# A change to a kernel

A Trainium2 kernel in Tile for eight cores. Each change is traced through the code before it is run; then its result is given, and at the end why.

## The inputs

From the reference program:

~~~python
D_MODEL = 2048
BATCH = 1
SEQ = 256
DEPTH = 1
CHUNK = 64
EPS = 1e-6
M_WIDTH = D_MODEL // 2
M_HEADS = 4
M_HEAD_DIM = M_WIDTH // M_HEADS
CONV_WIDTH = 4
S_WIDTH = D_MODEL // 4
S_GROUP = 16
S_GROUPS = S_WIDTH // S_GROUP
S_STATE = 64
STEP_MIN = 1e-3
STEP_MAX = 1e-1
N_BRANCH = 2
IN_COLS = 2 * M_WIDTH + S_WIDTH + N_BRANCH * D_MODEL
FFN_HIDDEN = ((-(-8 * D_MODEL // 3) + 255) // 256) * 256
kernel_name = 'hybrid_mlstm_s5_gated_block'
_first_inputs = setup_float32
_narrow_inputs = setup_float32
~~~

The reference program's inputs, by name, type and shape, before any split over the cores:

~~~text
x: bfloat16 [1, 256, 2048]
norm_mix_g: bfloat16 [1, 2048]
w_in: bfloat16 [1, 2048, 6656]
conv_w: bfloat16 [1, 4, 1024]
conv_b: bfloat16 [1, 1024]
w_q: bfloat16 [1, 4, 256, 256]
w_k: bfloat16 [1, 4, 256, 256]
w_v: bfloat16 [1, 4, 256, 256]
w_if: bfloat16 [1, 3072, 8]
b_if: bfloat16 [1, 8]
mh_norm_g: bfloat16 [1, 1024]
skip: bfloat16 [1, 1024]
w_up_m: bfloat16 [1, 1024, 2048]
s5_a_re: bfloat16 [1, 32, 64]
s5_a_im: bfloat16 [1, 32, 64]
s5_log_step: bfloat16 [1, 32]
s5_b_re: bfloat16 [1, 32, 64, 16]
s5_b_im: bfloat16 [1, 32, 64, 16]
s5_c_re: bfloat16 [1, 32, 16, 64]
s5_c_im: bfloat16 [1, 32, 16, 64]
s5_d: bfloat16 [1, 512]
w_glu: bfloat16 [1, 512, 512]
b_glu: bfloat16 [1, 512]
w_up_s: bfloat16 [1, 512, 2048]
b_gate: bfloat16 [1, 4096]
w_out: bfloat16 [1, 2048, 2048]
norm_ffn_g: bfloat16 [1, 2048]
w_ffn_gate: bfloat16 [1, 2048, 5632]
w_ffn_up: bfloat16 [1, 2048, 5632]
w_ffn_down: bfloat16 [1, 5632, 2048]
norm_final_g: bfloat16 [2048]
~~~

## The kernel

This version passes the check below. Parts that the changes do not touch are left out, as marked.

~~~python
import math
import numpy as np
import ml_dtypes
import concourse.bass as bass
from concourse import mybir
from concourse.libnrt import PhysicalAddress, logical_to_physical_core_id
from concourse.replica_groups import get_dma_mask_from_physical
BF = mybir.dt.bfloat16
F32 = mybir.dt.float32
AF = mybir.ActivationFunctionType
OP = mybir.AluOpType
ALL8 = ("core_a", "core_b", "hbm")
HEAD = ("core_a", "core_b")
EPS = 1e-6
MAGIC = 12582912.0
def input_shard_spec():
    return {
        "conv_w": (None, None, HEAD),
        "conv_b": (None, HEAD),
        "w_q": (None, HEAD, None, None),
        "w_k": (None, HEAD, None, None),
        "w_v": (None, HEAD, None, None),
        "mh_norm_g": (None, ALL8),
        "skip": (None, ALL8),
        "w_up_m": (None, None, ALL8),
        "w_up_s": (None, None, ALL8),
        "s5_a_re": (None, ALL8, None),
        "s5_a_im": (None, ALL8, None),
        "s5_log_step": (None, ALL8),
        "s5_b_re": (None, ALL8, None, None),
        "s5_b_im": (None, ALL8, None, None),
        "s5_c_re": (None, ALL8, None, None),
        "s5_c_im": (None, ALL8, None, None),
        "s5_d": (None, ALL8),
        "w_out": (None, None, ALL8),
        "norm_ffn_g": (None, ALL8),
        "w_ffn_gate": (None, None, ALL8),
        "w_ffn_up": (None, None, ALL8),
        "w_ffn_down": (None, ALL8, None),
    }
def _consts():
    p = np.arange(128)
    r, q = p // 16, p % 16
    maskc = np.zeros((128, 2, 2, 64))
    for j in range(2):
        for i in range(2):
            g = 2 * j + i
            maskc[64 * i:64 * i + 64, 0, j, 16 * g:16 * g + 16] = 1
            maskc[64 * i:64 * i + 64, 1, j, 16 * g:16 * g + 16] = -1
    cb = np.concatenate([np.eye(128), maskc.reshape(128, 256)], axis=1)
    sel2 = (p[:, None] // 8 == p[None, :] // 8).astype(np.float64)
    cf = np.stack([p, 7 + 8 * q, 8 * q + r], axis=1)
    pc = np.zeros((8, 128, 2))
    for c in range(8):
        for s in range(8):
            for o in (0, 64):
                pc[c, o + s * 8 + c // 2, 0] = 1
                pc[c, o + s * 8 + 4 + c // 2, 1] = 1
    f = np.float32
    return cb.astype(ml_dtypes.bfloat16), cf.astype(f), sel2.astype(f), pc.astype(f)
def kernel(tc, ins, outs):
    nc = tc.nc
    out = outs[0]
    V, S, G, T, SP = nc.vector, nc.scalar, nc.gpsimd, nc.tensor, nc.sync
# ... lines 65 to 68 left out
    dpc = nc.inline_tensor(npc, name="pc_tab")
    pid = SP.partition_id()
    par = pid % 2
    hd = pid // 2
    SYNC = mybir.DependencyInfo(mybir.DependencyClass.Sync, mybir.DependencyReason.DATA)
    with (
        tc.sbuf_pool(name="sb", bufs=1) as pool,
        tc.sbuf_pool(name="ra", bufs=1) as pra,
        tc.sbuf_pool(name="rb", bufs=1) as prb_,
        tc.sbuf_pool(name="rc", bufs=1) as prc,
        tc.sbuf_pool(name="tmp", bufs=2) as tmp,
        tc.psum_pool(name="ps", bufs=8) as psp,
    ):
        places = {
            "xs": (pra, 0), "wx": (pra, 8), "xT": (pra, 16), "wg0": (pra, 24), "wg1": (pra, 32), "wop": (pra, 40), "wu": (pra, 44),
            "bu": (pra, 0), "y1": (pra, 2), "y2": (pra, 4), "zz": (pra, 6),
            "lf": (pra, 8), "Fc": (pra, 9), "av": (pra, 10), "Mx": (pra, 11), "e2": (pra, 12), "zt": (pra, 13), "om": (pra, 14), "skx": (pra, 15),
            "wfd0": (pra, 0), "wfd1": (pra, 4), "wfd2": (pra, 8), "wfd3": (pra, 12), "wfd4": (pra, 16), "wfd5": (pra, 20),
            "wf1": (pra, 24),
            "jk0": (prb_, 12), "jk1": (prb_, 14), "jk2": (prb_, 16), "jk3": (prb_, 18), "jk4": (prb_, 4), "jk5": (prb_, 6),
            "wglu": (prb_, 0), "wum": (prb_, 8), "wout": (prb_, 12),
            "hT": (prb_, 12), "db0": (prb_, 0), "db1": (prb_, 2), "db2": (prb_, 4), "db3": (prb_, 6), "gfx": (prb_, 8), "db4": (prb_, 7), "jkf0": (prb_, 10), "jkf1": (prb_, 10), "zg0": (prb_, 16), "zg1": (prb_, 18),
            "ph": (prc, 0), "gt0": (prc, 0), "gt1": (prc, 2), "scm": (prb_, 4), "z1": (prb_, 4), "qa": (prb_, 6), "sky": (prb_, 7), "rd": (prc, 2),
        }
        def sb(shape, dt, name):
            if name in places:
                p, o = places[name]
                return p.tile(shape, dt, name=name, tag=name, offset=o * 1024)
            return pool.tile(shape, dt, name=name)
        def tp(shape, dt, tag):
            return tmp.tile(shape, dt, name=tag, tag=tag)
        cnt = [0]
        def ps(shape, dt=F32):
            cnt[0] += 1
            return psp.tile(shape, dt, name="ps%d" % cnt[0], tag="b")
        def ld(out, in_, eng=None, after=None):
            d = (eng or SP).dma_start(out=out, in_=in_)
            if after is not None:
                tc.add_manual_dep(d.ins, after.ins.name, SYNC, reason="order of loads")
            return d
        with tc.manual_schedule():
            rG = sb([64, 2, 256], BF, "rG")
            rS = sb([64, 8, 256], BF, "rS")
            rM = sb([128, 8, 256], BF, "rM")
            rMg = [sb([128, 8, 2, 128], BF, "rMg%d" % t) for t in range(2)]
            rX = sb([128, 2, 8, 2, 128], BF, "rX")
            rQ = sb([8, 2, 256], BF, "rQ")
            rR = sb([128, 2, 256], BF, "rR")
            dparts = ((0, (0, 1)), (0, (2, 3)), (1, (0, 1)), (1, (2,)), (1, (3,)))
            rD = [sb([128, len(f), 512], BF, "rD%d" % j) for j, (_, f) in enumerate(dparts)]
            rE = sb([128, 8, 256], BF, "rE")
            rO = [sb([128, 8, 256], BF, "rO%d" % j) for j in range(2)]
            xs = sb([128, 2, 2048], BF, "xs")
            xv = ins["x"][0].rearrange("(tt p) d -> p tt d", p=128)
# ... lines 123 to 134 left out
            W = ins["w_in"][0].rearrange("(p k) c -> p k c", k=16)
# ... lines 136 to 158 left out
            for i in range(2):
                ld(wx[:, 8 * i:8 * i + 8, :], W[:, 8 * i:8 * i + 8, bass.ds(pid * 128, 128)])
            ld(wu[:], W[:, :, bass.ds(2048 + pid * 64, 64)])
            ld(cb[:, 128:384], dcb[:, 128:384])
            wq = sb([128, 2, 256], BF, "wq")
# ... lines 164 to 167 left out
            WIF = ins["w_if"][0]
            ld(wif[:, 0:2, :], WIF[bass.ds(hd * 256, 256), :].rearrange("(c p) g -> p c g", p=128))
            ld(wif[:, 2:4, :], WIF[bass.ds(hd * 256 + 1024, 256), :].rearrange("(c p) g -> p c g", p=128))
            ld(wif[:, 4, :], WIF[bass.ds(pid * 128 + 2048, 128), :])
            ld(bifr[:], ins["b_if"][0].rearrange("(g o) -> g o", o=1))
            ld(wop[:, 0:8, :], W[:, 0:8, bass.ds(1024 + pid * 128, 128)])
            ld(wk[:], ins["w_k"][0, 0].rearrange("(c p) e -> p c e", p=128))
            wvv = ins["w_v"][0, 0].rearrange("(c p) e -> p c e", p=128)
            ld(wv[:, :, 0:128], wvv[:, :, bass.ds(par * 128, 128)])
            ld(wv[:, :, 128:256], wvv[:, :, bass.ds(128 - par * 128, 128)])
            bgv = ins["b_gate"][0].rearrange("(b d) -> b d", b=2)
            for b in range(2):
                ld(prB[2 + 2 * b:4 + 2 * b, :], bgv[b, bass.ds(pid * 256, 256)].rearrange("(c p) -> c p", p=128))
            wglu = sb([128, 4, 512], BF, "wglu")
            wum = sb([128, 8, 256], BF, "wum")
            wus = sb([128, 4, 256], BF, "wus")
            xo = sb([128, 2, 256], BF, "xo")
            ident = cb[:, 0:128]
            maskc = cb[:, 128:384].rearrange("p (s j c) -> p s j c", s=2, j=2)
            negI = sb([128, 128], BF, "negI")
            ones = sb([128, 128], BF, "ones")
            mask = sb([128, 384], BF, "mask")
            wide = sb([128, 256], BF, "wide")
            selres = sb([128, 128], BF, "selres")
            iota = sb([128, 256], F32, "iota")
            sel2 = sb([128, 128], F32, "sel2")
            cc_cm = tc.collective(replica_groups=[list(range(8))],
                                  shared_outs=[t[:] for t in (rG, rS, rM, *rMg, rX, rQ, rR, *rD, rE, *rO)], sems=20)
            with cc_cm as cc:
                sems = iter(cc.sems)
                def exch(dst, src, dst_tile, **kw):
                    sem = next(sems)
                    inc = cc.remote_dma_broadcast_einops(dst, src, remote_sem=sem, **kw)
                    cc.wait_inc(sem, inc, acquire=[dst_tile[:]])
                epst = sb([128, 1], F32, "epst")
                hpi = sb([128, 1], F32, "hpi")
                zero = sb([128, 1], F32, "zero")
                onec = sb([128, 1], F32, "onec")
                lne = sb([128, 1], F32, "lne")
                forty = sb([128, 1], F32, "forty")
                tiny = sb([128, 1], F32, "tiny")
                wz = sb([128, 512], BF, "wz")
                xm = sb([128, 2, 260], BF, "xm")
                V.memset(wz[:], 0.0)
                pair = (V.partition_id() // 2) * 2
                pidG = G.partition_id()
                parG = pidG % 2
                for t, v in ((epst, EPS), (hpi, math.pi / 2), (zero, 0.0), (onec, 1.0), (lne, math.log(EPS)), (forty, 40.0), (tiny, 1e-18)):
                    V.memset(t[:], v)
                V.memset(xm[:, :, 0:4], 0.0)
                V.memset(ones[:], 1.0)
                V.tensor_tensor_scan(out=iota[:], data0=onec[:].to_broadcast([128, 256]), data1=onec[:].to_broadcast([128, 256]), initial=-1.0,
                                     op0=OP.mult, op1=OP.add)
                def warm(n):
                    pw_ = ps([128, 512])
                    for _ in range(n):
                        T.matmul(pw_[:, 0:256], lhsT=wz[:, 0:128], rhs=wz[:, 0:256], start=True, stop=True)
# ... lines 225 to 247 left out
                def sumsq(eng, tt, slot, o, n):
                    jk = sb([128, 1024], BF, "jk%d" % jkn[0])
                    jkn[0] += 1
                    xa = xs[:, tt, o:o + n]
                    if eng is S:
                        S.activation(jk[:, 0:n], xa, AF.Square, accum_out=ss[:, tt, slot:slot + 1])
                    else:
                        V.scalar_tensor_tensor(out=jk[:, 0:n], in0=xa, scalar=1.0, in1=xa, op0=OP.mult, op1=OP.mult, accum_out=ss[:, tt, slot:slot + 1])
                def radd(tt):
                    V.tensor_reduce(out=sst[:, tt:tt + 1], in_=ss[:, tt, :], axis=mybir.AxisListType.X, op=OP.add)
                def rnorm(tt):
                    S.activation(r1[:, tt:tt + 1], sst[:, tt:tt + 1], AF.Ln, scale=1.0 / 2048, bias=epst[:])
                    S.activation(r1[:, tt:tt + 1], r1[:, tt:tt + 1], AF.Exp, scale=-0.5)
                def mkdg(tt):
                    V.tensor_scalar(out=dg[:, tt, :], in0=ident, scalar1=r1[:, tt:tt + 1], scalar2=None, op0=OP.mult)
                xsv = xs[:].rearrange("p tt (q k) -> p tt k q", k=16)
                ptb = {}
                def xpose(tt, b):
                    pt = ps([128, 4, 128])
                    for kk in range(4):
                        T.matmul(pt[:, kk, :], lhsT=xsv[:, tt, 4 * b + kk, :], rhs=dg[:, tt, :], start=True, stop=True)
                    ptb[tt, b] = pt
                def evac_dve(tt, b):
                    V.tensor_tensor(out=xT[:, 4 * b:4 * b + 4, tt * 128:tt * 128 + 128], in0=ptb[tt, b][:],
                                    in1=gmf[:, 4 * b:4 * b + 4].unsqueeze(2).to_broadcast([128, 4, 128]), op=OP.mult)
                def evac_act(tt, b):
                    for kk in range(4):
                        k = 4 * b + kk
                        S.activation(xT[:, k, tt * 128:tt * 128 + 128], ptb[tt, b][:, kk, :], AF.Copy, scale=gmf[:, k:k + 1])
# ... lines 277 to 329 left out
                V.tensor_scalar(out=selres[:], in0=iota[:, 0:128], scalar1=cf[:, 2:3], scalar2=None, op0=OP.is_equal)
                toks = [slice(0, 128), slice(128, 256)]
                def proj(dst, w, c0, cn, ks=range(16), tok=slice(0, 256)):
                    for k in ks:
                        T.matmul(dst, lhsT=w[:, k, c0:c0 + cn], rhs=xT[:, k, tok], start=(k == 0), stop=(k == 15))
                pxm = ps([128, 256])
                proj(pxm[:], wx, 0, 128)
                xmo = sb([128, 256], BF, "xmo")
                i_xmo = S.activation(xmo[:], pxm[:], AF.Copy)
                exch(rE[:], xmo[:], rE, repeat="R p f -> S p R f")
                ld(wop[:, 8:16, :], W[:, 8:16, bass.ds(1024 + pid * 128, 128)], after=i_xmo)
                ld(prB[0:1, :], ins["mh_norm_g"][:, :])
# ... lines 342 to 346 left out
                def load_gate(b, k0, k1, after=None):
                    return ld(wg[b][:, k0:k1, :], W[:, k0:k1, bass.ds(2560 + b * 2048 + pid * 256, 256)], after=after)
                load_gate(1, 0, 8)
                load_gate(1, 8, 16)
# ... lines 351 to 382 left out
                for ri in range(2):
                    V.tensor_tensor(out=bb[:, :, ri, :], in0=sB[:, ri, :, :], in1=cfrb, op=OP.mult)
                    V.tensor_tensor(out=u1[:, :, ri, :], in0=sB[:, 1 - ri, :, :], in1=cfib, op=OP.mult)
                V.tensor_copy(xm[:, :, 4:260], rE[:, bass.ds(pair, 2), :])
                V.tensor_tensor(out=bb[:, :, 0, :], in0=bb[:, :, 0, :], in1=u1[:, :, 0, :], op=OP.subtract)
                V.tensor_tensor(out=bb[:, :, 1, :], in0=bb[:, :, 1, :], in1=u1[:, :, 1, :], op=OP.add)
                Z = sb([128, 2, 2, 64], BF, "Z")
                sC2 = sb([64, 2, 2, 64], BF, "sC2")
                G.tensor_copy(sC2[:], sC[:].unsqueeze(2).to_broadcast([64, 2, 2, 64]))
                G.tensor_copy(xo[:], xs[:, :, bass.ds(pidG * 256, 256)])
                pcg = sb([64, 256], BF, "pcg")
                for i in range(2):
# ... lines 395 to 407 left out
                BT = sb([64, 2, 2, 128], BF, "BT")
# ... lines 409 to 413 left out
                CT = sb([128, 3, 2, 64], BF, "CT")
# ... lines 415 to 442 left out
                def drive(j):
                    pbs[j] = ps([128, 2, 256])
                    for ri in range(2):
                        T.matmul(pbs[j][:, ri, :], lhsT=BT[:, j, ri, :], rhs=uT[:], start=True, stop=True)
                    S.activation(bu[:, j, :, :], pbs[j][:], AF.Copy)
                drive(0)
                pg = ps([8, 256])
                for i, s in enumerate((qT[:, 0, :], qT[:, 1, :], kT[:, 0, :], kT[:, 1, :])):
                    T.matmul(pg[:], lhsT=wifs[:, i, :], rhs=s, start=(i == 0), stop=False)
                T.matmul(pg[:], lhsT=wif[:, 4, :], rhs=vT[:], start=False, stop=True)
                gp = sb([8, 2, 256], BF, "gp")
                S.activation(gp[:, 0, :], pg[:], AF.Identity, bias=bif8[:])
# ... lines 455 to 461 left out
                i_gp = V.scalar_tensor_tensor(out=gp[:, 1, :], in0=pg[:], scalar=bif8[:], in1=gp[:, 0, :], op0=OP.add, op1=OP.subtract)
                exch(rG[:].rearrange_multi_partition("(r g) i t -> r g i t", g=8), gp[:], rG, repeat="R g i t -> S R g i t")
                V.tensor_tensor(out=y2[:, 0, :, :], in0=bu[:, 0, :, :], in1=snb[0], op=OP.mult)
                load_gate(0, 0, 8, after=i_gp)
                load_gate(0, 8, 16)
                ld(wus[:], ins["w_up_s"][0].rearrange("(r p) c -> p r c", p=128))
                ld(wglu[:], ins["w_glu"][0].rearrange("(r p) c -> p r c", p=128))
                ld(wum[:], ins["w_up_m"][0].rearrange("(r p) c -> p r c", p=128))
                wout = sb([128, 8, 2, 256], BF, "wout")
                WO = ins["w_out"][0].rearrange("(r j p) c -> p r j c", j=2, p=128)
                ld(wout[:, :, 0, :], WO[:, :, 0, :])
                pB = ps([128, 12], BF)
                T.transpose(pB[:], prB[:], ident[0:12, 0:12])
                pcB = sb([128, 12], F32, "pcB")
                pcH = sb([128, 12], F32, "pcH")
                S.activation(pcB[:], pB[:], AF.Copy)
                G.tensor_scalar(out=pcH[:], in0=pcB[:], scalar1=0.5, scalar2=None, op0=OP.mult)
                s5f = sb([64, 1], F32, "s5f")
                G.tensor_copy(s5f[:], s5d[:])
                proj(po[:], wop, 0, 128, range(8, 14))
                to = sb([128, 256], F32, "to")
                V.tensor_tensor(out=y1[:, 1, :, :], in0=bu[:, 1, :, :], in1=csb[1], op=OP.mult)
                V.tensor_tensor(out=y2[:, 1, :, :], in0=bu[:, 1, :, :], in1=snb[1], op=OP.mult)
                pzr = [None, None]
                def zrot(j):
                    pr_ = ps([128, 2, 256])
                    T.matmul(pr_[:, 0, :], lhsT=ident, rhs=y1[:, j, 0, :], start=True, stop=False)
                    T.matmul(pr_[:, 0, :], lhsT=ident, rhs=y2[:, j, 1, :], start=False, stop=True)
                    T.matmul(pr_[:, 1, :], lhsT=ident, rhs=y1[:, j, 1, :], start=True, stop=False)
                    T.matmul(pr_[:, 1, :], lhsT=negI[:], rhs=y2[:, j, 0, :], start=False, stop=True)
                    pzr[j] = pr_
                zrot(0)
                pif = [None, None]
                def gsum(i):
                    pif[i] = ps([128, 256])
                    for part in range(2):
                        T.matmul(pif[i][:], lhsT=pcg[:, 128 * i:128 * i + 128], rhs=rG[:, part, :], start=(part == 0), stop=(part == 1))
                gsum(1)
                lf = sb([128, 256], F32, "lf")
# ... lines 501 to 524 left out
                def scan(j, ri):
                    mb = mag[:, j:j + 1].to_broadcast([128, 256])
                    V.tensor_tensor_scan(out=zz[:, j, ri, :], data0=mb, data1=pzr[j][:, ri, :], initial=0.0, op0=OP.mult, op1=OP.add)
# ... lines 528 to 558 left out
                py = ps([64, 256])
                T.matmul(py[:], lhsT=CT[:, 0, 0, :], rhs=y1[:, 0, 0, :], start=True, stop=False)
                T.matmul(py[:], lhsT=CT[:, 2, 0, :], rhs=y2[:, 0, 0, :], start=False, stop=False)
                T.matmul(py[:], lhsT=CT[:, 0, 1, :], rhs=y1[:, 1, 0, :], start=False, stop=False)
                T.matmul(py[:], lhsT=CT[:, 2, 1, :], rhs=y1[:, 1, 1, :], start=False, stop=False)
                T.matmul(py[:], lhsT=CT[:, 1, 1, :], rhs=y2[:, 1, 1, :], start=False, stop=False)
                T.matmul(py[:], lhsT=CT[:, 2, 1, :], rhs=y2[:, 1, 0, :], start=False, stop=True)
                V.tensor_tensor(out=scm[:], in0=psc[:], in1=mask[:], op=OP.mult)
                dd0 = sb([128, 384], F32, "dd0")
                S.activation(dd0[:, 0:256], Mx[:], AF.Exp, scale=-1.0, bias=ac[:, 0:1])
                S.activation(dd0[:, 256:384], Mx[:, 128:256], AF.Exp, scale=-1.0, bias=ac[:, 1:2])
                e2 = sb([128, 256], F32, "e2")
                G.tensor_tensor(out=e2[:], in0=Fc[:], in1=Mx[:], op=OP.add)
                gt = [sb([128, 2, 256], F32, "gt%d" % b) for b in range(2)]
                def gate(b, c):
                    S.activation(gt[b][:, c, :], (pg0, pg1)[b][c][:], AF.Tanh, scale=0.5, bias=pcH[:, 2 + 2 * b + c:3 + 2 * b + c])
                ys = sb([64, 256], F32, "ys")
                yw = sb([64, 256], F32, "yw")
                gs = sb([64, 256], BF, "gs")
                sc = sb([128, 384], BF, "sc")
                G.tensor_scalar(out=skx[:], in0=xc[:, bass.ds(parG, 1), :].rearrange("p o t -> p (o t)"), scalar1=pcB[:, 1:2], scalar2=None, op0=OP.mult)
                G.tensor_tensor(out=skx[:], in0=to[:], in1=skx[:], op=OP.mult)
                G.memset(rO[1][:], 0.0)
                S.activation(e2[:], e2[:], AF.Exp, scale=-2.0, bias=lne[:])
                V.scalar_tensor_tensor(out=sc[:], in0=dd0[:], scalar=1.0, in1=scm[:], op0=OP.min, op1=OP.mult)
                V.scalar_tensor_tensor(out=ys[:], in0=uT[:], scalar=s5f[:], in1=py[:], op0=OP.mult, op1=OP.add)
                S.activation(yw[:], ys[:], AF.Square, scale=math.sqrt(0.044715))
                V.scalar_tensor_tensor(out=yw[:], in0=yw[:], scalar=1.0, in1=ys[:], op0=OP.add, op1=OP.mult)
                V.tensor_scalar(out=yw[:], in0=yw[:], scalar1=-26.0, scalar2=None, op0=OP.max)
                proj(pg0[0][:], wg[0], 0, 128, range(7, 12))
                pn = [ps([128, 256]) for _ in range(2)]
                pd = ps([128, 256])
                for dst, l0, l1 in ((pn[1], vs[:, 0, 128:256], vs[:, 1, 128:256]), (pn[0], vs[:, 0, 0:128], vs[:, 1, 0:128]), (pd, ones[:], ones[:])):
                    T.matmul(dst[:], lhsT=l0, rhs=sc[:, 0:256], start=True, stop=False)
                    T.matmul(dst[:, 128:256], lhsT=l1, rhs=sc[:, 256:384], start=False, stop=True)
                sq = sb([128, 2, 256], BF, "sq")
                zt = sb([128, 256], F32, "zt")
# ... lines 596 to 613 left out
                S.preload_act_table_set("silu_and_others")
                exch(rS[:], gs[:], rS, repeat="R p f -> S p R f")
                om = sb([128, 256], F32, "om")
                omb = sb([128, 256], BF, "omb")
                V.scalar_tensor_tensor(out=om[:], in0=qa[:], scalar=pcB[:, 0:1], in1=zt[:], op0=OP.mult, op1=OP.mult)
                i_om = V.tensor_tensor(out=omb[:], in0=om[:], in1=skx[:], op=OP.add)
                exch(rM[:], omb[:], rM, repeat="R p f -> S p R f")
                gate(1, 0)
                gate(0, 0)
# ... lines 623 to 625 left out
                for r in (0, 2):
                    V.tensor_copy(yr[0:64, r:r + 2, :], rS[:, 2 * r:2 * r + 4:2, :])
                    V.tensor_copy(yr[64:128, r:r + 2, :], rS[:, 2 * r + 1:2 * r + 4:2, :])
                pxo = ps([128, 2, 256], BF)
                for c in range(2):
# ... lines 631 to 640 left out
                WG = ins["w_ffn_gate"][0].rearrange("(r j p) c -> p r j c", j=2, p=128)
                WU = ins["w_ffn_up"][0].rearrange("(r j p) c -> p r j c", j=2, p=128)
                wf = [None, None]
                def load_f(j, i, g, after=None):
                    if wf[j] is None:
                        wf[j] = sb([128, 8, 1408], BF, "wf%d" % j)
                    ld(wf[j][:, 2 * i:2 * i + 2, 704 * g:704 * g + 704], (WU if g else WG)[:, 2 * i:2 * i + 2, j, :], after=after)
                ld(wout[:, :, 1, :], WO[:, :, 1, :], after=i_om)
                load_f(0, 0, 0)
# ... lines 650 to 657 left out
                i_mg = None
                for t, tok in enumerate(toks):
                    if t == 1:
                        proj(pgh[1][:], wg[0], 128, 128, range(4, 16), tok)
                    S.activation(gt[0][:, 1, tok], pgh[t][:], AF.Tanh, scale=0.5, bias=pcH[:, 3:4])
                    mg = sb([128, 2, 128], BF, "mg%d" % t)
                    pym = [ps([128, 128]) for _ in range(2)]
# ... lines 665 to 667 left out
                    for c in range(2):
                        for r in range(8):
                            T.matmul(pym[c][:], lhsT=wum[:, r, c * 128:c * 128 + 128], rhs=rM[:, r, tok], start=(r == 0), stop=(r == 7))
                    for c in range(2):
                        for r in range(4):
                            T.matmul(pys[c][:], lhsT=wus[:, r, c * 128:c * 128 + 128], rhs=yg[:, r, tok], start=(r == 0), stop=(r == 3))
                    for g, m, p in ((0, m0, pym), (1, m1, pys)):
                        for c in range(2):
                            V.scalar_tensor_tensor(out=m[:, c, :], in0=gt[g][:, c, tok], scalar=1.0, in1=p[c][:], op0=OP.add, op1=OP.mult)
                    i_mg = V.scalar_tensor_tensor(out=mg[:], in0=m1[:], scalar=0.5, in1=m0[:], op0=OP.mult, op1=OP.add)
                    exch(rMg[t][:], mg[:], rMg[t], repeat="R p c f -> S p R c f")
                load_f(0, 1, 0, after=i_mg)
                warm(8)
# ... lines 681 to 683 left out
                i_xgs = []
                for t, tok in enumerate(toks):
                    xg = sb([128, 2, 128], BF, "xg%d" % t)
                    px = [ps([128, 128]) for _ in range(2)]
                    for c in range(2):
                        for j in range(2):
                            for r in range(8):
                                T.matmul(px[c][:], lhsT=wout[:, r, j, c * 128:c * 128 + 128], rhs=rMg[t][:, r, j, :],
                                         start=(j == 0 and r == 0), stop=(j == 1 and r == 7))
                        i_xg = V.scalar_tensor_tensor(out=xg[:, c, :], in0=px[c][:], scalar=pcH[:, 6 + c:7 + c], in1=xog[:, c, tok], op0=OP.mult, op1=OP.add)
                    i_xgs.append(i_xg)
                    sem = next(sems)
                    inc = cc.remote_dma_broadcast_einops(rX[:, t], xg[:], remote_sem=sem, repeat="R p c f -> S p R c f")
                    cc.wait_inc(sem, inc, acquire=[rX[:, t]])
                    for c in range(2):
                        i_x1 = V.scalar_tensor_tensor(out=x1[:, c, tok], in0=px[c][:], scalar=0.5, in1=xoT[:, c, tok], op0=OP.mult, op1=OP.add)
                    S.activation(x1q[:, :, tok], x1[:, :, tok], AF.Square)
                pf = [ps([128, 2, 256]) for _ in range(5)] + [ps([128, 256])]
                r2 = sb([128, 256], F32, "r2")
                def ffn_mm(i, j, rs=range(8), t=None):
                    tok = slice(0, 256) if t is None else toks[t]
                    for gu, o in ((None, 640),) if i == 5 else ((0, i * 128), (1, 768 + i * 128)):
                        dst = pf[5][:, tok] if i == 5 else pf[i][:, gu, tok]
                        for r in rs:
                            rhs = rX[:, :, r, j, :] if t is None else rX[:, t, r, j, :]
                            T.matmul(dst, lhsT=wf[j][:, r, o:o + 128], rhs=rhs, start=(j == 0 and r == 0 and gu != 1 and t == 0),
                                     stop=(j == 1 and r == 7 and gu != 0))
# ... lines 711 to 732 left out
                V.tensor_tensor(out=q1[:, 1, :], in0=pq2[0:1, :], in1=q1[:, 0, :], op=OP.subtract)
                exch(rQ[:].rearrange_multi_partition("(r o) i t -> r o i t", o=1), q1[:], rQ, repeat="R o i t -> S R o i t")
                xr = sb([128, 2, 256], BF, "xr")
                i_xr = V.tensor_copy(xr[:], pxr[:])
                exch(rR[:].rearrange_multi_partition("(r q) tt f -> r q tt f", q=16), xr[:], rR,
                     rearrange="R (S q) tt f -> S R q tt f")
                load_f(1, 1, 1, after=i_xr)
                for i in (2, 3):
                    load_f(1, i, 0)
                    load_f(1, i, 1)
                WD = ins["w_ffn_down"][0]
                wfd = []
                for i in range(6):
                    n = 128 if i < 5 else 64
                    t = sb([128, 2048], BF, "wfd%d" % i)
                    ld(t[0:n, :], WD[i * 128:i * 128 + n, :])
                    if i == 5:
                        ld(t[64:128, :], WD[576:640, :])
                    wfd.append(t)
                ld(sel2[:], ds2[:])
                gf = sb([128, 256], BF, "gf")
                gfv = ins["norm_final_g"][:].rearrange("(f c) -> f c", f=8)
                for q in range(16):
                    ld(gf[8 * q:8 * q + 8, :], gfv)
                for rr in range(2, 4):
                    for i in (5, 0, 1, 2, 3, 4):
                        ffn_mm(i, 0, (2 * rr, 2 * rr + 1))
                pr2 = ps([128, 256])
                for i in range(2):
                    T.matmul(pr2[:], lhsT=ones[0:8, :], rhs=rQ[:, i, :], start=(i == 0), stop=(i == 1))
                S.activation(r2[:], pr2[:], AF.Ln, scale=1.0 / 2048, bias=epst[:])
                S.activation(r2[:], r2[:], AF.Exp, scale=-0.5)
                S.preload_act_table_set("silu_and_others")
                hT = sb([128, 6, 256], BF, "hT")
                G.memset(hT[64:128, 5, :], 0.0)
                ga = sb([128, 6, 256], BF, "ga")
                ub = sb([128, 6, 256], BF, "ub")
                for rr in range(4):
                    for i in (5, 0, 1):
                        ffn_mm(i, 1, (2 * rr, 2 * rr + 1))
                for i in (5, 0, 1, 2, 3, 4):
                    if i in (2, 3, 4):
                        ffn_mm(i, 1)
                    n = 128 if i < 5 else 64
                    gr = tp([128, 256], F32, "gr")
                    if i == 5:
                        V.tensor_tensor(out=ub[0:64, 0, :], in0=pf[5][64:128, :], in1=r2[64:128, :], op=OP.mult)
                        V.tensor_tensor(out=gr[0:64, :], in0=pf[5][0:64, :], in1=r2[0:64, :], op=OP.mult)
                    else:
                        V.tensor_tensor(out=gr[:], in0=pf[i][:, 0, :], in1=r2[:], op=OP.mult)
                        V.tensor_tensor(out=ub[64:128, i, :], in0=pf[i][0:64, 1, :], in1=r2[0:64, :], op=OP.mult)
                        V.tensor_tensor(out=ub[0:64, i + 1, :], in0=pf[i][64:128, 1, :], in1=r2[64:128, :], op=OP.mult)
                    S.activation(ga[0:n, i, :], gr[0:n, :], AF.Silu)
                    if i < 5:
                        V.tensor_tensor(out=hT[:, i, :], in0=ga[:, i, :], in1=ub[:, i, :], op=OP.mult)
                    if i == 4:
                        V.tensor_tensor(out=hT[0:64, 5, :], in0=ga[0:64, 5, :], in1=ub[0:64, 5, :], op=OP.mult)
                S.preload_act_table_set("natural_log_exp_and_others")
                ov = out[0].rearrange("(tt r q) (e f) -> tt q e r f", tt=2, r=8, e=8)
                pz2, s3, zg, r3, sqs = {}, {}, {}, {}, {}
                cols = [slice(256 * h, 256 * h + 256) for h in range(2)]
                dbs, pds = {}, {}
                def down_mm(part, k, js=range(6)):
                    tt, fcs = dparts[part]
                    if part not in dbs:
                        dbs[part] = sb([128, len(fcs), 512], BF, "db%d" % part)
                    if (part, k) not in pds:
                        pds[part, k] = [ps([128, 256]) for _ in range(2)] if part == 4 else [ps([128, 512])]
                    w = 512 // len(pds[part, k])
                    for h, pdn in enumerate(pds[part, k]):
                        for i in js:
                            o = fcs[k] * 512 + h * w
                            T.matmul(pdn[:], lhsT=hT[:, i, tt * 128:tt * 128 + 128], rhs=wfd[i][:, o:o + w], start=(i == 0), stop=(i == 5))
                def down_out(part, k):
                    db, pd_ = dbs[part], pds[part, k]
                    if part == 4:
                        S.activation(db[:, k, cols[0]], pd_[0][:], AF.Copy)
                        r = V.tensor_copy(db[:, k, cols[1]], pd_[1][:])
                    elif k == 0:
                        r = V.tensor_copy(db[:, k, :], pd_[0][:])
                    else:
                        r = S.activation(db[:, k, :], pd_[0][:], AF.Copy)
                    if k == len(dparts[part][1]) - 1:
                        exch(rD[part][:].rearrange_multi_partition("(r q) k f -> r q k f", q=16), db[:], rD[part],
                             rearrange="R (S q) k f -> S R q k f")
                    return r
                def gather(tt, fcs):
                    if tt not in pz2:
                        pz2[tt] = ps([128, 256])
                        T.matmul(pz2[tt][:], lhsT=selres[:], rhs=rR[:, tt, :], start=True, stop=False)
                    for part, (t, fs) in enumerate(dparts):
                        for k, fc in enumerate(fs):
                            if t == tt and fc in fcs:
                                for h in range(2):
                                    e = 2 * fc + h
                                    T.matmul(pz2[tt][:], lhsT=wide[:, 7 - e:135 - e], rhs=rD[part][:, k, cols[h]], start=False, stop=(e == 7))
                def stats(tt):
                    s3[tt] = sb([128, 1], F32, "s3%d" % tt)
                    jkf = sb([128, 256], F32, "jkf%d" % tt)
                    zg[tt] = sb([128, 256], F32, "zg%d" % tt)
                    S.activation(jkf[:], pz2[tt][:], AF.Square, accum_out=s3[tt][:])
                    V.tensor_tensor(out=zg[tt][:], in0=pz2[tt][:], in1=gf[:], op=OP.mult)
                def scale(tt):
                    ps3 = ps([128, 1])
                    T.matmul(ps3[:], lhsT=sel2[:], rhs=s3[tt][:], start=True, stop=True)
                    r3[tt] = sb([128, 1], F32, "r3%d" % tt)
                    S.activation(r3[tt][:], ps3[:], AF.Ln, scale=1.0 / 2048, bias=epst[:])
                    S.activation(r3[tt][:], r3[tt][:], AF.Exp, scale=-0.5)
                ob = [sb([128, 256], BF, "ob%d" % j) for j in range(2)]
                def emit(tt):
                    V.tensor_scalar(out=ob[tt][:], in0=zg[tt][:], scalar1=r3[tt][:], scalar2=None, op0=OP.mult)
                def store(eng, tt, j):
                    return eng.dma_start(out=ov[tt].rearrange("q e r f -> (q e) r f")[64 * j:64 * j + 64], in_=rO[tt][64 * j:64 * j + 64, :, :])
                for js in (range(4), range(4, 6)):
                    for k in range(2):
                        down_mm(0, k, js)
                for k in range(2):
                    down_out(0, k)
                for k in range(2):
                    down_mm(1, k)
                    down_out(1, k)
                down_mm(2, 0)
                down_out(2, 0)
                gather(0, (0, 1))
                down_mm(2, 1)
                down_out(2, 1)
                gather(0, (2, 3))
                stats(0)
                down_mm(3, 0, range(4))
                scale(0)
                down_mm(3, 0, range(4, 6))
                emit(0)
                exch(rO[0][:], ob[0][:], rO[0], repeat="R p f -> S p R f")
                down_out(3, 0)
                down_mm(4, 0)
                i_db = down_out(4, 0)
                for j in range(2):
                    st = store(SP, 0, j)
                    tc.add_manual_dep(st.ins, i_db.ins.name, SYNC, reason="order of stores")
                gather(1, (0, 1, 2, 3))
                stats(1)
                scale(1)
                emit(1)
                rsem = [next(sems) for _ in range(4)]
                quarters = [slice(32 * j, 32 * j + 32) for j in range(4)]
                for arm in tc.SwitchCoreId([mybir.EngineType.Pool], n=512):
                    first = arm.logical - arm.logical % 8
                    to_phys = logical_to_physical_core_id(first, arm.node_id_4)
                    pa = PhysicalAddress.from_phys(to_phys, node_id=arm.node_id_4)
                    for j in range(4):
                        cc.remote_dma(rO[1][quarters[j], arm.logical % 8, :], ob[1][quarters[j], :], remote_sem=rsem[j], pid=pa.pnc, routing_id=pa.rid,
                                      dma_engine_mask=get_dma_mask_from_physical(arm.pa.phys, to_phys))
                    if arm.logical == first:
                        total = sum(get_dma_mask_from_physical(logical_to_physical_core_id(first + r, arm.node_id_4), to_phys).bit_count() for r in range(8))
                        for j in range(4):
                            cc.wait_inc(rsem[j], total, acquire=[rO[1][quarters[j], :, :]])
                for j in range(4):
                    dst = ov[1].rearrange("q e r f -> (q e) r f")[quarters[j]]
                    (SP if j % 2 == 0 else S).dma_start(out=dst, in_=rO[1][quarters[j], :, :])
~~~

## The check

Each version is built for the chip and then run in the instruction-level simulator with its race detector on. The run must end, and the outputs must be finite and agree with the reference within bounds. A version can fail by a data race, a semaphore race, a deadlock, NaN or inf, wrong values, a read of memory that it has not written, or a refusal by the build. The simulator fills memory that was never written with NaN and refuses most reads of bytes that still belong to an earlier tile. Tile gives a tile its slot at its first write; tiles of one tag take their slots in the order in which the code first writes them, while other ready work may be reordered; a deadlock over slots is found when the kernel is built.

## Change 1, to the kernel above

~~~diff
--- before.py
+++ after.py
@@ -36,7 +36,6 @@
         "norm_ffn_g": (None, ALL8),
         "w_ffn_gate": (None, None, ALL8),
         "w_ffn_up": (None, None, ALL8),
-        "w_ffn_down": (None, ALL8, None),
     }
 def _consts():
     p = np.arange(128)
@@ -83,7 +82,7 @@
             "xs": (pra, 0), "wx": (pra, 8), "xT": (pra, 16), "wg0": (pra, 24), "wg1": (pra, 32), "wop": (pra, 40), "wu": (pra, 44),
             "bu": (pra, 0), "y1": (pra, 2), "y2": (pra, 4), "zz": (pra, 6),
             "lf": (pra, 8), "Fc": (pra, 9), "av": (pra, 10), "Mx": (pra, 11), "e2": (pra, 12), "zt": (pra, 13), "om": (pra, 14), "skx": (pra, 15),
-            "wfd0": (pra, 0), "wfd1": (pra, 4), "wfd2": (pra, 8), "wfd3": (pra, 12), "wfd4": (pra, 16), "wfd5": (pra, 20),
+            "wfd0": (pra, 0), "wfd1": (pra, 4), "wfd2": (pra, 8), "wfd3": (pra, 12), "wfd4": (pra, 16), "wfd5": (pra, 20), "wfd6": (pra, 22),
             "wf1": (pra, 24),
             "jk0": (prb_, 12), "jk1": (prb_, 14), "jk2": (prb_, 16), "jk3": (prb_, 18), "jk4": (prb_, 4), "jk5": (prb_, 6),
             "wglu": (prb_, 0), "wum": (prb_, 8), "wout": (prb_, 12),
@@ -192,7 +191,7 @@
             iota = sb([128, 256], F32, "iota")
             sel2 = sb([128, 128], F32, "sel2")
             cc_cm = tc.collective(replica_groups=[list(range(8))],
-                                  shared_outs=[t[:] for t in (rG, rS, rM, *rMg, rX, rQ, rR, *rD, rE, *rO)], sems=20)
+                                  shared_outs=[t[:] for t in (rG, rS, rM, *rMg, rX, rQ, rR, *rD, rE, *rO)], sems=21)
             with cc_cm as cc:
                 sems = iter(cc.sems)
                 def exch(dst, src, dst_tile, **kw):
@@ -209,7 +208,10 @@
                 wz = sb([128, 512], BF, "wz")
                 xm = sb([128, 2, 260], BF, "xm")
                 V.memset(wz[:], 0.0)
-                pair = (V.partition_id() // 2) * 2
+                pidV = V.partition_id()
+                pair = (pidV // 2) * 2
+                mate = pair + (1 - pidV % 2)
+                parT = T.partition_id() % 2
                 pidG = G.partition_id()
                 parG = pidG % 2
                 for t, v in ((epst, EPS), (hpi, math.pi / 2), (zero, 0.0), (onec, 1.0), (lne, math.log(EPS)), (forty, 40.0), (tiny, 1e-18)):
@@ -472,6 +474,7 @@
                 ld(wout[:, :, 0, :], WO[:, :, 0, :])
                 pB = ps([128, 12], BF)
                 T.transpose(pB[:], prB[:], ident[0:12, 0:12])
+                G.memset(rO[1][:], 0.0)
                 pcB = sb([128, 12], F32, "pcB")
                 pcH = sb([128, 12], F32, "pcH")
                 S.activation(pcB[:], pB[:], AF.Copy)
@@ -578,7 +581,6 @@
                 sc = sb([128, 384], BF, "sc")
                 G.tensor_scalar(out=skx[:], in0=xc[:, bass.ds(parG, 1), :].rearrange("p o t -> p (o t)"), scalar1=pcB[:, 1:2], scalar2=None, op0=OP.mult)
                 G.tensor_tensor(out=skx[:], in0=to[:], in1=skx[:], op=OP.mult)
-                G.memset(rO[1][:], 0.0)
                 S.activation(e2[:], e2[:], AF.Exp, scale=-2.0, bias=lne[:])
                 V.scalar_tensor_tensor(out=sc[:], in0=dd0[:], scalar=1.0, in1=scm[:], op0=OP.min, op1=OP.mult)
                 V.scalar_tensor_tensor(out=ys[:], in0=uT[:], scalar=s5f[:], in1=py[:], op0=OP.mult, op1=OP.add)
@@ -742,13 +744,14 @@
                     load_f(1, i, 1)
                 WD = ins["w_ffn_down"][0]
                 wfd = []
-                for i in range(6):
-                    n = 128 if i < 5 else 64
-                    t = sb([128, 2048], BF, "wfd%d" % i)
-                    ld(t[0:n, :], WD[i * 128:i * 128 + n, :])
-                    if i == 5:
-                        ld(t[64:128, :], WD[576:640, :])
-                    wfd.append(t)
+                for i in range(5):
+                    wfd.append(sb([128, 2048], BF, "wfd%d" % i))
+                    ld(wfd[i][:], WD[bass.ds(pid * 704 + i * 128, 128), :])
+                wfd5 = sb([128, 4, 256], BF, "wfd5")
+                wfd6 = sb([64, 512], BF, "wfd6")
+                for o, pp in ((0, pid), (64, hd * 2 + (1 - par))):
+                    ld(wfd5[o:o + 64, :, :], WD[bass.ds(pp * 704 + 640, 64), :].rearrange("p (f b) -> p f b", f=4)[:, :, bass.ds(par * 256, 256)])
+                ld(wfd6[:], WD[bass.ds(pid * 704 + 640, 64), 1536:2048])
                 ld(sel2[:], ds2[:])
                 gf = sb([128, 256], BF, "gf")
                 gfv = ins["norm_final_g"][:].rearrange("(f c) -> f c", f=8)
@@ -764,7 +767,6 @@
                 S.activation(r2[:], r2[:], AF.Exp, scale=-0.5)
                 S.preload_act_table_set("silu_and_others")
                 hT = sb([128, 6, 256], BF, "hT")
-                G.memset(hT[64:128, 5, :], 0.0)
                 ga = sb([128, 6, 256], BF, "ga")
                 ub = sb([128, 6, 256], BF, "ub")
                 for rr in range(4):
@@ -779,21 +781,27 @@
                         V.tensor_tensor(out=ub[0:64, 0, :], in0=pf[5][64:128, :], in1=r2[64:128, :], op=OP.mult)
                         V.tensor_tensor(out=gr[0:64, :], in0=pf[5][0:64, :], in1=r2[0:64, :], op=OP.mult)
                     else:
+                        if i == 4:
+                            V.tensor_tensor(out=ub[0:64, 5, :], in0=pf[4][64:128, 1, :], in1=r2[64:128, :], op=OP.mult)
+                            V.tensor_tensor(out=hT[0:64, 5, :], in0=ga[0:64, 5, :], in1=ub[0:64, 5, :], op=OP.mult)
+                            exch(rS[:], hT[0:64, 5, :], rS, repeat="R p f -> S p R f")
                         V.tensor_tensor(out=gr[:], in0=pf[i][:, 0, :], in1=r2[:], op=OP.mult)
                         V.tensor_tensor(out=ub[64:128, i, :], in0=pf[i][0:64, 1, :], in1=r2[0:64, :], op=OP.mult)
-                        V.tensor_tensor(out=ub[0:64, i + 1, :], in0=pf[i][64:128, 1, :], in1=r2[64:128, :], op=OP.mult)
+                        if i < 4:
+                            V.tensor_tensor(out=ub[0:64, i + 1, :], in0=pf[i][64:128, 1, :], in1=r2[64:128, :], op=OP.mult)
                     S.activation(ga[0:n, i, :], gr[0:n, :], AF.Silu)
                     if i < 5:
                         V.tensor_tensor(out=hT[:, i, :], in0=ga[:, i, :], in1=ub[:, i, :], op=OP.mult)
-                    if i == 4:
-                        V.tensor_tensor(out=hT[0:64, 5, :], in0=ga[0:64, 5, :], in1=ub[0:64, 5, :], op=OP.mult)
+                V.tensor_copy(hT[64:128, 5, :], rS[:, bass.ds(mate, 1), :].rearrange("p o f -> p (o f)"))
                 S.preload_act_table_set("natural_log_exp_and_others")
                 ov = out[0].rearrange("(tt r q) (e f) -> tt q e r f", tt=2, r=8, e=8)
                 pz2, s3, zg, r3, sqs = {}, {}, {}, {}, {}
                 cols = [slice(256 * h, 256 * h + 256) for h in range(2)]
                 dbs, pds = {}, {}
-                def down_mm(part, k, js=range(6)):
+                def down_mm(part, k, js=(0, 1, 2, 3, 5, 4)):
                     tt, fcs = dparts[part]
+                    tok = slice(tt * 128, tt * 128 + 128)
+                    fc = fcs[k]
                     if part not in dbs:
                         dbs[part] = sb([128, len(fcs), 512], BF, "db%d" % part)
                     if (part, k) not in pds:
@@ -801,8 +809,13 @@
                     w = 512 // len(pds[part, k])
                     for h, pdn in enumerate(pds[part, k]):
                         for i in js:
-                            o = fcs[k] * 512 + h * w
-                            T.matmul(pdn[:], lhsT=hT[:, i, tt * 128:tt * 128 + 128], rhs=wfd[i][:, o:o + w], start=(i == 0), stop=(i == 5))
+                            if i < 5:
+                                o = fc * 512 + h * w
+                                T.matmul(pdn[:], lhsT=hT[:, i, tok], rhs=wfd[i][:, o:o + w], start=(i == 0), stop=(i == 4))
+                            elif part == 4:
+                                T.matmul(pdn[:], lhsT=hT[0:64, 5, tok], rhs=wfd6[:, h * w:h * w + w], start=False, stop=False)
+                            else:
+                                T.matmul(pdn[:, bass.ds(parT * 256, 256)], lhsT=hT[:, 5, tok], rhs=wfd5[:, fc, :], start=False, stop=False)
                 def down_out(part, k):
                     db, pd_ = dbs[part], pds[part, k]
                     if part == 4:
@@ -843,14 +856,13 @@
                     V.tensor_scalar(out=ob[tt][:], in0=zg[tt][:], scalar1=r3[tt][:], scalar2=None, op0=OP.mult)
                 def store(eng, tt, j):
                     return eng.dma_start(out=ov[tt].rearrange("q e r f -> (q e) r f")[64 * j:64 * j + 64], in_=rO[tt][64 * j:64 * j + 64, :, :])
-                for js in (range(4), range(4, 6)):
+                for part in range(2):
                     for k in range(2):
-                        down_mm(0, k, js)
-                for k in range(2):
-                    down_out(0, k)
-                for k in range(2):
-                    down_mm(1, k)
-                    down_out(1, k)
+                        down_mm(part, k, (0, 1, 2, 3))
+                for part in range(2):
+                    for k in range(2):
+                        down_mm(part, k, (5, 4))
+                        down_out(part, k)
                 down_mm(2, 0)
                 down_out(2, 0)
                 gather(0, (0, 1))
@@ -858,9 +870,9 @@
                 down_out(2, 1)
                 gather(0, (2, 3))
                 stats(0)
-                down_mm(3, 0, range(4))
+                down_mm(3, 0, (0, 1, 2, 3))
                 scale(0)
-                down_mm(3, 0, range(4, 6))
+                down_mm(3, 0, (5, 4))
                 emit(0)
                 exch(rO[0][:], ob[0][:], rO[0], repeat="R p f -> S p R f")
                 down_out(3, 0)
~~~

### Trace

1. Hunks in order.
- `input_shard_spec` drops `w_ffn_down`, so each core receives all 5632 rows.
- `places` gains `wfd6` at `pra` 22 KiB.
- `sems=20` becomes 21.
- New values: `pidV`, `mate` (Vector) and `parT` (Tensor).
- `G.memset(rO[1][:], 0.0)` moves up, next to `T.transpose(pB...)`.
- `wfd0..4` load with an offset of `pid * 704`; `wfd5` becomes [128,4,256]; `wfd6` [64,512] is new.
- `G.memset(hT[64:128, 5, :])` goes.
- At i == 4 the product for `hT[0:64, 5, :]` moves up and is broadcast into `rS`. After the loop `hT[64:128, 5, :]` is copied from `rS`.
- `down_mm` gets a new chunk order, a register-held PSUM column and a part 4 branch. The calls for parts 0, 1 and 3 are reordered.

2. Rows of `WD`. FFN_HIDDEN: -(-16384 // 3) = 5462, plus 255 is 5717, // 256 = 22, times 256 = 5632; per core 704. Core 0 reads rows 0..703: `wfd0..4` take 0..639 and the tail is 640..703. Core 7 starts at 4928 and its tail is 5568..5631, the last row of the tensor. The mate is `hd * 2 + (1 - par)`: core 0 gives 1, core 5 gives 4, core 7 gives 6, and no value exceeds 7. All reads stay in bounds.

3. Columns. The view "p (f b) -> p f b" with f=4 has b=512; `bass.ds(par * 256, 256)` ends at 512 at most. The two sides are [64,4,256] each. `wfd5[o:o + 64]` covers partitions 0..63 (own) and 64..127 (mate), so all 128 are written. `wfd6` takes columns 1536..2047 into [64,512]. Two register offsets sit on one DRAM access, one for rows and one for columns; rows and columns are each addressed that way separately in `WIF` and `W`.

4. Placement in `pra`. `wfd5` is 4*256*2 = 2048 bytes, 20480..22527. `wfd6` is 1024 bytes, 22528..23551. `wf1` starts at 24576. The old `wfd5` held 20480..24575, so the same earlier owner, `xT` (from 16384), has to be released. No new overlap appears.

5. Semaphore count. One each for `rE`, `rG`, `rS`, `rM`, `rQ`, `rR` makes 6; `rMg` 2 and `rX` 2 make 10; `rD` 5 makes 15; `rO[0]` 16; `rsem` 4 makes 20. The extra `exch` makes 21, so `next(sems)` does not run out. The second `rS` exchange takes its own semaphore, so no earlier increment can meet its wait. Every core draws in the same program order.

6. Can a peer overwrite `rS` while a slow core still copies it into `yr`? The first contents are read by the four `V.tensor_copy(yr...)`. `mg` needs `pys`, which multiplies `yg`; the printed lines give `yg` as the next stage of that branch, although its production from `yr` is left out. Independently, those copies precede every later V instruction in that core's in-order queue, including the `i_mg` operation whose result is broadcast. A peer's `hT[0:64, 5, :]` needs `ffn_mm`, which reads `rX[:, :, r, j, :]` for every r, thus data from all eight cores, and each core's `xg` needs its wait for `rMg`. So every core's `yr` copies precede any second write to `rS`. The Vector queue is strict FIFO and completion of the later `mg` is awaited by the sender. The chain closes the race.

7. Does the reused `rS` deliver the right bytes locally? `cc.wait_inc(sem, inc, acquire=[dst_tile[:]])` makes `rS` newly written before the later `V.tensor_copy(hT[64:128, 5, :], rS[:, bass.ds(mate, 1), :]...)`. Source shapes are [64,256] both times. `mate` is 1,0,3,2,5,4,7,6 for cores 0..7, within 8 slots. The copy reads partitions 0..63 and writes 64..127, the form of `yr[64:128, ...]`.

8. Early product at i == 4. `ffn_mm(4, 1)` runs at the top of the trip, so `pf[4][64:128, 1, :]` is complete; `ga[0:64, 5, :]` was made in trip i == 5, the first. `ub[0:64, 5, :]` is written on the line before its use. For i = 0..3 `ub[0:64, i + 1, :]` is still written under `if i < 4`. Two SBUF inputs of the product both start at partition 0. The one PSUM input of the `ub` line is legal for Vector.

9. Unwritten half of `hT`. The removed memset filled 64..127 of chunk 5. Now the copy fills all 64 partitions and 256 columns before `hT[:, 5, tok]` is read as a 128-row operand. Part 4 reads only `hT[0:64, 5, tok]` against 64-row `wfd6`. No stale bytes are read.

10. Sum check. For an ordinary part, an even core adds its own and its mate's tail rows in columns 0..255 of the 512 block, the odd mate does so in 256..511. Each tail row therefore counts once per column. Part 4 is `(1, (3,))`, token half 1, fc 3: each core adds only its own tail rows, over both halves h, from columns 1536..2047. Again once. Chunks 0..4 stay per core.

11. Accumulation. The order is 0,1,2,3,5,4 with `start=(i == 0)` and `stop=(i == 4)`. The first matmul spans all 512 columns, so per the Trainium skill on PSUM it clears the bank's bits and sets those columns; the tail matmul adds in 256 of them, then chunk 4 adds in all. The other half simply lacks an addition. 256 fp32 columns from 0 or 256 stay in the bank. `parT` is a Tensor register value used on Tensor. Is a register-held PSUM start refused for a matmul? The skill describes register-held PSUM starts for Vector and Scalar and states no refusal for Tensor, so this stays the residual doubt.

12. PSUM slots. `pf` holds six banks; parts 0 and 1 now open four tiles before any evacuation. The two remaining slots serve the first; others need `pf[5]`, `pf[0]` and so on, read by V operations that depend on `ffn_mm` only, all earlier on PE. The four tiles are released by `down_out` before `down_mm(2, 0)`. No cycle forms.

13. Waiting for the mate. The send depends on trip i == 4's early V lines; the receiving V copy comes after them on every core, and PE reaches chunk 5 after chunks 0..3. No core must receive before it can send, so no hang.

14. `rO[1]` memset. It now precedes `G.tensor_scalar(out=pcH[:]...)` on the same queue. Each Q7 core takes its shares in order, so a completed `pcH` implies a completed memset; `pcH` feeds `gate`, then `mg`, then the peers. Remote writes to `rO[1]` come far later.

15. Weighing. The riskiest new access is the second broadcast into `rS`, closed by the all-core dependence of `ffn_mm` on `rX`. The dynamic PSUM column on PE and its acceptance by the build remain the smaller uncertainty. The forecast is a pass.

Verdict before the run: it passes the check (chance of passing: 79 in 100).

### Result

The version passed the check.

## Why change 1 passed

A near version failed with a data race:

~~~text
concourse.bass_interp.WorkerRaceCondition: Worker process crashed during simulation: 1 (exit code 1)
Worker 1 raised bass_rust.RaceCondition: Multi-core race on rO1_131: prior op issued by core 0, current op issued by core 3 (detected on core 0)
WRITE(rO1_131) without proper synchronization with prior op WRITE(rO1_131) which is core 0 Pool instruction #39, but this WRITE is only synchronized with core 0 Pool instructions through #38.
Prior Instruction I-687 :  PL Memset out=[dt.bfloat16@rO1_131_set:[[2048, 128], [1, 2048]]] mode=Const constant=0  update:S[Pool_88]++1 layer=timed_kernel
[cut]
~~~

From that version to this one:

~~~diff
--- before.py
+++ after.py
@@ -475,4 +475,5 @@
                 pB = ps([128, 12], BF)
                 T.transpose(pB[:], prB[:], ident[0:12, 0:12])
+                G.memset(rO[1][:], 0.0)
                 pcB = sb([128, 12], F32, "pcB")
                 pcH = sb([128, 12], F32, "pcH")
@@ -581,5 +582,4 @@
                 G.tensor_scalar(out=skx[:], in0=xc[:, bass.ds(parG, 1), :].rearrange("p o t -> p (o t)"), scalar1=pcB[:, 1:2], scalar2=None, op0=OP.mult)
                 G.tensor_tensor(out=skx[:], in0=to[:], in1=skx[:], op=OP.mult)
-                G.memset(rO[1][:], 0.0)
                 S.activation(e2[:], e2[:], AF.Exp, scale=-2.0, bias=lne[:])
                 V.scalar_tensor_tensor(out=sc[:], in0=dd0[:], scalar=1.0, in1=scm[:], op0=OP.min, op1=OP.mult)
~~~

The place most easily broken is `rO[1]`. Every core zeroes its own copy with `G.memset(rO[1][:], 0.0)`, and in the last phase peers write into core 0's copy through `cc.remote_dma(rO[1][quarters[j], ...`. No handshake stands between the memset and those writes, so the memset has to be ordered before them by some chain of waits that leaves core 0 after the memset.

In the near version the memset stood after the two `skx` operations. The message shows core 3's write synchronized with core 0's Pool instructions only through #38, while the memset is #39: the last Pool result that reached core 3 was the one just before it, in code order the `skx` product, which `omb` reads before being broadcast.

Here the memset stands before `G.tensor_scalar(out=pcH[:]...)` and the two `skx` operations. Waiting for any of those Pool results covers the memset. `omb` reads `skx` and is broadcast into `rM`; each peer's `pym` reads `rM`, and that leads through `mg`, `xg`, the FFN and the output rows to its `remote_dma`. The deciding rule, that a Pool wait covers only instructions up to its count, is the message's. The removed `G.memset(hT[64:128, 5, :], 0.0)` was a later Pool instruction.

The trace in hindsight. The forecast was right. Step 14 decided it: it named the moved memset, the later `pcH` on the same queue and the path to the peers, though step 15 ranked the `rS` broadcast as riskier.

Step 12 is false in "depend on `ffn_mm` only": the Vector reads that free `pf[5]` and `pf[0]` also take `r2`, which comes from `pr2` and so from the `rQ` exchange. Its two remaining slots hold: `pr2 = ps([128, 256])` follows the six `pf` tiles, but the `Ln` that reads it comes before those Vector reads, so its slot is free again first. The no-cycle finding stands, since nothing that those frees wait for needs a down tile.

Step 6 left the `yg` lines unseen but closed independently. Step 11's doubt, a register-held PSUM column on a matmul, is settled for build and simulator only; the chip is not run.

To carry over. When a local memset initializes a buffer that peers later write without a handshake after the memset, check that its completion, or that of some compute instruction issued after it on the same engine, is waited for and travels to every writer before its remote write.
